# A change to a kernel

A Trainium2 kernel in raw Bass. Each change is traced through the code before it is run; then its result is given, and at the end why.

## The inputs

From the reference program:

~~~python
D_MODEL = 1024
BATCH = 1
SEQ = 256
DEPTH = 2
D_MIX = D_MODEL
SSD_INNER = D_MODEL // 2
SSD_HEAD_DIM = 64
SSD_HEADS = SSD_INNER // SSD_HEAD_DIM
SSD_GROUPS = 2
SSD_HEADS_PER_GROUP = SSD_HEADS // SSD_GROUPS
SSD_STATE = 64
SSD_CONV = 4
SSD_CHUNK = 128
SSD_CONV_DIM = SSD_INNER + 2 * SSD_GROUPS * SSD_STATE
DT_MIN = 0.001
DT_MAX = 0.1
MLA_HEADS = 4
MLA_Q_RANK = D_MODEL // 4
MLA_KV_RANK = D_MODEL // 8
MLA_NOPE = 64
MLA_ROPE = 32
MLA_V = 64
MLA_OUT = MLA_HEADS * MLA_V
MLA_SCALE = (MLA_NOPE + MLA_ROPE) ** -0.5
MLA_Q_BLOCK = 128
ROPE_THETA = 10000.0
GM_GROUPS = 4
GM_GROUP_DIM = 64
GM_WIDTH = GM_GROUPS * GM_GROUP_DIM
GM_CHUNK = 128
IN_SIZES = (SSD_INNER, SSD_INNER, SSD_GROUPS * SSD_STATE, SSD_GROUPS * SSD_STATE, SSD_HEADS,
            MLA_Q_RANK, MLA_KV_RANK, MLA_ROPE, GM_WIDTH, GM_WIDTH)
D_IN = sum(IN_SIZES)
D_FF = 2816
N_EXPERTS = 8
TOP_K = 2
DN_ALPHA = (2 * DEPTH) ** 0.25
DN_BETA = (8 * DEPTH) ** -0.25
LN_EPS = 1e-5
RMS_EPS = 1e-6
def setup_inputs(seed=0):
    out = dict(first_inputs(seed))
    for name, value in second_inputs(seed + 1).items():
        if name != "x":
            out[name + "_2"] = value
    return out
def setup_inputs(seed=0):
    import zlib
    import numpy as np
    out = dict(_drawn_inputs(seed))
    spreads = {}
    factors = {'ssd_conv_b': 3.813,
     'ssd_d': 4.956,
     'ssd_norm_w': 4.964,
     'mla_q_norm': 8.0,
     'mla_kv_norm': 8.0,
     'gm_ln_g': 8.0,
     'gm_ln_b': 8.0,
     'b_mod_2': 3.017,
     'norm_mix_2': 8.0,
     'moba_q_norm_2': 8.0,
     'moba_k_norm_2': 8.0,
     'moba_out_norm_2': 8.0,
     'diff_q_norm_2': 8.0,
     'diff_k_norm_2': 8.0,
     'diff_lambda_2': 4.617,
     'diff_subln_2': 8.0,
     'norm_ffn_2': 7.094}
    for name, (base, spread) in spreads.items():
        noise = np.random.default_rng([zlib.crc32(name.encode()), seed]).standard_normal(out[name].shape)
        drawn = base * np.exp(spread * noise) if base else spread * noise
        out[name] = __import__('jax').numpy.asarray(drawn.astype(out[name].dtype))
    for name, factor in factors.items():
        out[name] = (out[name] * factor).astype(out[name].dtype)
    return out
~~~

## The kernel

This version passes the check below. Parts that the changes do not touch are left out, as marked.

~~~python
from contextlib import ExitStack, nullcontext
import concourse.bass as bass
from concourse import mybir
F32 = mybir.dt.float32
I32 = mybir.dt.int32
F32R = mybir.dt.float32r
ALU = mybir.AluOpType
ACT = mybir.ActivationFunctionType
AXX = mybir.AxisListType.X
ALPHA = (2 * 2) ** 0.25
LAM_INIT = [0.2, 0.35550906759096926]
MLA_SCALE = 96 ** -0.5
# ... lines 13 to 17 left out
C_ID, C_TRI, C_MASK, C_SM, C_IOTA, C_ROPE, C_INV, C_ONE = 0, 128, 256, 640, 768, 896, 960, 968
# ... lines 19 to 30 left out
    def wait_ge(self, sem, value):
        return self
    def then_inc(self, sem, by):
        return self
# ... lines 35 to 53 left out
        before, self.held[b] = self.held[b], key
# ... lines 55 to 58 left out
def hybrid_kernel(nc, a, out):
    ctx = ExitStack()
    with ctx:
# ... lines 62 to 87 left out
        cols = sb("cols", [128, 8, 16])
# ... lines 89 to 96 left out
        small = sb("small", [128, 2, 24])
# ... lines 98 to 124 left out
        bank = [ctx.enter_context(nc.psum_tensor(f"bank{i}", [128, 512], F32)) for i in range(8)]
        Y = [bank[0:2], bank[2:4]]
# ... lines 127 to 136 left out
        ones = cst[:, C_ONE:C_ONE + 128]
# ... lines 138 to 164 left out
        ov1 = Y[0][0][:, :].rearrange("p (t h d) -> p t h d", t=2, h=4)
        GB = PT[:, 0:2048].rearrange("p (g t c) -> p g t c", g=2, t=2)
        VT = PT[:, 2048:4096].rearrange("p (t c) -> p t c", t=2)
        ov2 = [Y[0][t][:, :].rearrange("p (h d) -> p h d", h=8) for t in range(2)]
# ... lines 169 to 198 left out
                columns[name] = st[:, column[0]:column[0] + n]
                column[0] += n
            return columns[name]
        def bc(v, shape):
            return v.to_broadcast(shape)
        def acc_of(j):
            return acc[:, 1024 * j:1024 * j + 1024]
        ED = [[v.rearrange("p (h l) -> p h l", h=8) for v in pair] for pair in ((gate[1][:, :], gate[2][:, :]), (gate[0][:, :], gate[1][:, :]))]
        def sums_at(m, j):
            if m == 2 and j < 2:
# ... lines 209 to 215 stand in the diff
        def block(key, *parts):
            where[key] = len(plan)
            plan.append((key, parts))
        def kview(n, c):
            return lambda t: t[:, 0:n * c].rearrange("p (k c) -> p k c", k=n)
        def krows(w):
            return w.rearrange("(k p) c -> p k c", p=128)
        def mod_src(m):
            if m < 4:
                return a["ada_w"][m // 2, m % 2]
            return a["w_mod_2"][(m - 4) // 2, :, 3072 * (m % 2):3072 * (m % 2) + 3072]
        def mods(*which):
            return [(("mod", m, j, p), (kview(2, 1024), krows(mod_src(m)[256 * p:256 * p + 256, 1024 * j:1024 * j + 1024])))
                    for m, j in which for p in range(4)]
# ... lines 230 to 232 left out
        def rowblocks(key, w):
            return [((*key, i), (kview(2, 1024), krows(w[256 * i:256 * i + 256, :]))) for i in ((2, 3, 0, 1) if key[0] == "wout" else range(4))]
# ... lines 235 to 238 left out
        def ffn_blocks(*experts):
            res = []
            groups = [(x, g) for x in experts for g in range(6)]
            for G in range(len(groups) + 1):
                if G < len(groups):
                    (key, w1, w3, w2), g = groups[G]
                    for n, w in (("w1", w1), ("w3", w3)):
                        for k in halves_of(g):
                            if g < 5:
                                res.append(((*key, n, g, k), (kview(4, 512), krows(w[512 * k:512 * k + 512, 512 * g:512 * g + 512]))))
                            else:
                                res.append(((*key, n, g, k), (kview(8, 256), krows(w[:, 2560:2816]))))
                if G:
                    (key, w1, w3, w2), g = groups[G - 1]
                    for i in results_of(g):
                        res.append(((*key, "w2", i), (kview(2, 1024), krows(w2[256 * i:256 * i + 256, :]))))
            return res
        def weave(main, extra, lead=2, tail=1):
            res, e = [], 0
            for i, b in enumerate(main):
                res.append(b)
                upto = min(len(extra), max(0, -(-(i + 1 - lead) * len(extra) // (len(main) - lead - tail))))
                res += extra[e:upto]
                e = upto
            return res
        def put_blocks(blocks):
            for b in blocks:
                block(*b)
        first_mods, first_win = mods((0, 0), (0, 1)), win_blocks(0)
        put_blocks(first_mods + first_win[:1])
        own, next_ = mods((0, 2)), mods((1, 0), (1, 1))
        for i, n in enumerate((0, 1, 1, 1, 1, 2, 2)):
# ... lines 271 to 286 stand in the diff
        turn_of = {key: i for i, key in enumerate(split)}
        moe0, moe1 = turn_of["moe", 0, "w1", 0, 0], turn_of["moe", 7, "w2", 10]
        EARLY = 2
        STAGE = [("win", 0, 1280), ("ffn", 0, "w1", 0, 0), ("win", 1, 1280), ("moe", 0, "w1", 0, 0),
                 ("win2", 0, 0), ("ffn2", 0, "w1", 0, 0), ("win2", 1, 0), ("ffn2", 1, "w1", 0, 0)]
        END = [("wout", 0, 1), ("ffn", 0, "w2", 10), ("wout", 1, 1), ("moe", 0, "w1", 0, 0),
               ("wout2", 0, 3), ("ffn2", 0, "w2", 10), ("wout2", 1, 3), ("ffn2", 1, "w2", 10)]
        sums = {}
        TOGETHER = (1, 2, 3, 5, 6, 7)
        for m in range(8):
            for j in range(3):
                if (m, j) == (0, 2):
                    sums[turn_of["win", 0, 1024]] = [(0, 2)]
                    continue
                if m in TOGETHER and j < 2:
                    continue
                if j == 2 and m >= 6:
                    sums.setdefault(turn_of[("win2", 1, 2) if m == 6 else ("wout2", 1, 1)], []).append((m, j))
                    continue
                n = where["mod", m, j, 3]
                i = 2 + next((turn_of[k] for k, _ in plan[n:] if k in turn_of), len(split))
                while i < len(split) and (split[i][2] == "w3" or split[i][2] == "w1" and split[i][4] == 1):
                    i += 1
# ... lines 310 to 319 stand in the diff
                self.part = part
                self.prod, self.turn, self.small = (signal(f"{part}_{n}") for n in ("prod", "turn", "small"))
                self.hi, self.act = (signal(f"{part}_{n}") for n in ("hi", "act"))
                self.lo, self.vec = (signal(f"{part}_{n}") for n in ("lo", "vec"))
            def all(self):
                return self.prod, self.turn, self.small, self.hi, self.act, self.lo, self.vec
        main, many, few = Signals("main"), Signals("many"), Signals("few")
        s_acc, s_pool, s_drain = signal("acc"), signal("pool"), [signal("drain_" + e) for e in ("pe", "act", "dve")]
        s_ring = [signal(f"ring{i}", 16) for i in range(NS)]
        s_c2, s_cst, s_x, s_pa, s_pb, s_pd, s_sm, s_ang = (signal(n, 16) for n in ("c2", "cst", "x", "pa", "pb", "pd", "sm", "ang"))
# ... lines 330 to 335 left out
        def at(*name):
            if counting[0]:
                return main.act.sem, 0
            return when[name]
        def home(s, i):
            return s.part if moe0 + EARLY <= i <= moe1 else "main"
        def used_in(s, i):
            return s.part if moe0 <= i <= moe1 else "main"
        def use_of(s, key):
            return "use", "main" if key in WHOLE else used_in(s, turn_of[key]), key
        def tile_of(i):
            return ring_hi[i % NH], ring_lo[where[split[i]] % NS]
        def feeds(s, key):
            i = turn_of[key]
            return min(i + 2, moe1) if moe0 <= i <= moe1 else ahead(i)
        def buffers_before(key, g):
            if g >= 2:
                return key, g - 2
            return (("moe", key[1] - 1), g + 4) if key[0] == "moe" and key[1] else None
        def group_before(key, g):
            if g:
                return key, g - 1
            return (("moe", key[1] - 1), 5) if key[0] == "moe" and key[1] else None
        def ahead(i, look=2):
            for k in range(i + 2, i + look + 1):
                if k >= len(split) or (split[k][0:2] != split[i][0:2] and split[k][0] in ("win", "ffn", "win2", "ffn2", "moe")):
                    return min(k - 1, len(split) - 1)
            return min(i + look, len(split) - 1, moe0 + EARLY - 1 if i < moe0 else len(split))
        def tensor_program(pe):
# ... lines 365 to 383 left out
            def gemv(key):
                _, m, j, p = key
                w, ps = ring[where[key] % NS][:, :].rearrange("p (k c) -> p k c", k=2), Y[0][j]
                R.of_key["sum", m, j] = ps
                pe.wait_ge(*at("c silu"))
                pe.wait_ge(*at("arrived", where[key]))
                for k in range(2):
                    col = 2 * p + k + (0 if m < 4 else 8)
                    for i in range(8):
                        x = pe.matmul(ps[:, i:i + 1], w[:, k, 128 * i:128 * i + 128], csil[:, col:col + 1], start=p == 0 and k == 0 and i == 0, stop=False)
                x.then_inc(*main.prod(("mod used", m, j, p)))
            def first_gate(p):
                key = "mod", 0, 2, p
# ... lines 397 to 399 left out
                    for h in range(2):
                        psum2("gatesum", 0, h)
                pe.wait_ge(*at("arrived", where[key]))
                for k in range(2):
                    for h in range(2):
                        x = pe.matmul(R2.of("gatesum", 0, h)[:, :], bc(csil[:, 2 * p + k:2 * p + k + 1], [128, 128]), w[:, k, 512 * h:512 * h + 512],
                                      start=p == 0 and k == 0, stop=False)
                x.then_inc(*main.prod(("mod used", 0, 2, p)))
                if p == 3:
                    pe.wait_ge(*at("bias", 0, 2))
# ... lines 410 to 415 stand in the diff
                for i in range(8):
                    x = pe.matmul(ps[:, i:i + 1], v[:, 128 * i:128 * i + 128], ones[:, 0:1], start=False, stop=i == 7)
                x.then_inc(*main.small(("sum", 0, j)))
            def together(m):
                ps = psum("together", m)
                for j in range(2):
                    pe.wait_ge(*at("acc", m, j))
                    for i in range(8):
                        x = pe.matmul(ps[:, 8 * j + i:8 * j + i + 1], sums_at(m, j)[0][:, 128 * i:128 * i + 128], ones[:, 0:1], start=True, stop=True)
# ... lines 425 to 431 stand in the diff
                        ps = psum("sum", m, j)
                        pe.wait_ge(*at("acc", m, j))
                        for i in range(8):
                            x = pe.matmul(ps[:, i:i + 1], v[:, 128 * i:128 * i + 128], ones[:, 0:1], start=True, stop=True)
                        x.then_inc(*main.small(("sum", m, j)))
                    else:
                        pe.wait_ge(*at("acc", m, j))
                        for h in range(2):
                            ps = psum("gatesum", m, h)
                            x = pe.matmul(ps[:, :], ones, v[:, 512 * h:512 * h + 512], start=True, stop=True)
                            x.then_inc(*main.small(("gatesum", m, h), ("sum", m, j)))
# ... lines 443 to 464 left out
            def out_products(name, l, i, t, first, last):
                wh, wl = weights(main, name, l, i)
                for k in range(2):
                    kc, z = 2 * i + k, slice(128 * t, 128 * t + 128)
                    for h in range(2):
                        c = slice(1024 * k + 512 * h, 1024 * k + 512 * h + 512)
                        x = product(Y[t][h][:, :], hh[:, kc, z], yl[:, kc, z], wh[:, c], wl[:, c], first and k == 0, last and k == 1)
                return x
            def last_blocks(name, l, *blocks):
                for i in blocks:
                    summed(turn_of[name, l, i])
                for t in range(2):
                    for h in range(2):
                        for i in blocks:
# ... lines 479 to 481 left out
                            for k in range(2):
                                kc, z, c = 2 * i + k, slice(128 * t, 128 * t + 128), slice(1024 * k + 512 * h, 1024 * k + 512 * h + 512)
                                x = product(Y[t][h][:, :], hh[:, kc, z], yl[:, kc, z], wh[:, c], wl[:, c], False, i == blocks[-1] and k == 1)
                            if i == blocks[-1]:
                                x.then_inc(*main.prod(("Y", name, l, t, h), *([("use", "main", (name, l, i))] if t and h else [])))
# ... lines 487 to 499 left out
            def up(s, key, g, n, m, fresh):
                if n == "w1" and key[0] != "moe":
# ... lines 502 to 515 left out
            def down(s, key, i, tiles, y_free):
                if key[0] != "moe" and 0 in tiles:
# ... lines 518 to 523 left out
                for t in tiles:
                    if t == 0:
                        pe.wait_ge(*at(s.part, *key, "u", g, h))
                    for c in range(2):
                        j, z = 2 * h + c, slice(128 * t, 128 * t + 128)
                        for hf in range(2):
                            w = slice(1024 * c + 512 * hf, 1024 * c + 512 * hf + 512)
                            x = product(Y[t][hf][:, :], fuh[g % 2][:, j, z], ful[g % 2][:, j, z], wh[:, w], wl[:, w], i == 0 and c == 0, i == 10 and c == 1)
# ... lines 532 to 535 left out
            def last_down(s, key):
                for i in (9, 10):
                    if key[0] != "moe":
                        summed(turn_of[(*key, "w2", i)])
                for t in range(2):
                    for hf in range(2):
                        for i in (9, 10):
# ... lines 543 to 546 left out
                            for c in range(2):
                                w = slice(1024 * c + 512 * hf, 1024 * c + 512 * hf + 512)
                                j, z = 2 * h + c, slice(128 * t, 128 * t + 128)
                                x = product(Y[t][hf][:, :], fuh[g % 2][:, j, z], ful[g % 2][:, j, z], wh[:, w], wl[:, w], False, i == 10 and c == 1)
# ... lines 551 to 555 left out
            def attention(A, heads):
                n = len(heads)
                for i in range(n + 3):
# ... lines 559 to 565 left out
                    if 0 <= i - 3 < n:
# ... lines 567 to 578 left out
                        x.then_inc(*main.small((*A, "values", i - 3)))
                    if i < n:
                        for c, (q, k) in enumerate(heads[i]["qk"]):
# ... lines 582 to 587 left out
                            x.then_inc(*main.small((*A, "scores", i, c)))
                    yield
            def mixer1(l, m):
# ... lines 591 to 626 left out
                def latents_projected():
                    for t in range(2):
# ... lines 629 to 634 left out
                        x.then_inc(*main.small((*M, "q", t)))
                        ps = psum(*M, "kv", t)
                        x = pe.matmul(ps[:, :], latT[:, 2, 128 * t:128 * t + 128], wkv, start=True, stop=True)
                        x.then_inc(*main.small((*M, "kv", t)))
# ... lines 639 to 650 left out
                def decays():
# ... lines 652 to 655 left out
                    x = pe.matmul(ps[:, 16:24], ones, av_[:, 0, :], start=True, stop=True)
                    x.then_inc(*main.small((*M, "cs")))
                def contents():
                    for g in range(2):
# ... lines 660 to 665 left out
                        x.then_inc(*main.small((*M, "cb", g)))
                def differences(c):
                    for gg in range(2):
# ... lines 669 to 672 left out
                        x.then_inc(*main.small((*M, "ed", c, gg)))
# ... lines 674 to 684 left out
                def states():
# ... lines 686 to 690 left out
                    x.then_inc(*main.small((*M, "state")))
                def within_chunk(c):
# ... lines 693 to 696 left out
                    x.then_inc(*main.small((*M, "yd", c)))
                def across_chunks():
                    for g in range(2):
# ... lines 700 to 703 left out
                        x.then_inc(*main.small((*M, "yo", g)))
# ... lines 705 to 710 left out
                def spatial():
# ... lines 712 to 717 left out
                    x.then_inc(*main.small((*M, "gm")))
                def whole_block(i, y_free, first):
# ... lines 720 to 725 left out
                    for t in range(2):
                        for k in range(2):
                            for h in range(2):
                                c = 1024 * k + 512 * h
                                x = pe.matmul(Y[t][h][:, :], YT[:, 2 * i + k, 128 * t:128 * t + 128], w[:, c:c + 512], start=first and k == 0, stop=False)
# ... lines 731 to 776 left out
            def mixer2(l, m):
                M = ("m2", l)
                fresh = [True]
                def project(i):
                    summed(turn_of["win2", l, i])
                    wh, wl = weights(main, "win2", l, i)
# ... lines 783 to 791 left out
                    x.then_inc(*main.prod((*M, "proj", i), ("use", "main", ("win2", l, i))))
# ... lines 793 to 832 left out
                out_block("wout2", l, 0, [(*M, "moba read")], True)
# ... lines 834 to 836 left out
                out_block("wout2", l, 1, [], False)
# ... lines 838 to 841 left out
                last_blocks("wout2", l, 2, 3)
            def router():
# ... lines 844 to 849 left out
                x.then_inc(*main.small(("router",)))
# ... lines 851 to 859 left out
                for c, first in ((8, tri), (16, ones)):
                    pe.matmul(ps[:, c:c + 8], first, picked[:, 1, :], start=True, stop=False)
                    x = pe.matmul(ps[:, c:c + 8], ones, picked[:, 0, :], start=False, stop=True)
                x.then_inc(*main.small(("places",)))
            def gather_first(half):
# ... lines 865 to 871 left out
                x.then_inc(*main.small(("few", "gathered", 0, half)))
            def moe_all():
                y_free = {("moe", e): [("r", 2, t, h) if e == 0 else ("many", e - 1, "kept", t, h) for t in range(2) for h in range(2)] for e in range(8)}
                swiglu(many, [("moe", e) for e in range(8)], 3, y_free)
            def moe_picked():
                s = few
                def gather(p, q):
# ... lines 879 to 891 left out
                    x.then_inc(*s.small(("few", "gathered", p, q)))
# ... lines 893 to 904 left out
                def up(G, n):
                    e, g = divmod(G, 6)
                    ps, steps, c = psum("up", G, n), 8 // len(halves_of(g)), 256 * len(results_of(g))
                    for k in halves_of(g):
                        wh, wl = weights(s, "moe", e, n, g, k)
                        for q in range(steps):
# ... lines 911 to 914 left out
                            if kc == 3 and steps == 4:
                                x.then_inc(*s.prod(("use", "few", ("moe", e, n, g, k))))
                            if kc == 3 and n == "w1" and G:
                                turn(G - 1)
                    x.then_inc(*s.prod(("few", "up", G, n), ("use", "few", ("moe", e, n, g, k))))
                def down(G):
# ... lines 921 to 924 left out
                    for i in results_of(g):
                        wh, wl = weights(s, "moe", e, "w2", i)
                        pe.wait_ge(*at("few", "uT", G))
                        for c in range(2):
                            z = slice(512 * (G % 2) + 256 * (i % 2) + 128 * c, 512 * (G % 2) + 256 * (i % 2) + 128 * c + 128)
                            for h in range(2):
                                w = slice(1024 * c + 512 * h, 1024 * c + 512 * h + 512)
                                x = product(Y[e % 2][h][:, :], uhf[:, z], ulf[:, z], wh[:, w], wl[:, w], i == 0 and c == 0, i == 10 and c == 1)
                        x.then_inc(*s.prod(("few", "down", G), ("use", "few", ("moe", e, "w2", i))))
                def scatter(e, t):
                    for h in range(2):
# ... lines 936 to 941 left out
                        x.then_inc(*s.small(("few", "scattered", e, t, h)))
# ... lines 943 to 965 left out
            gemv(ON_PE[0])
            pe.wait_ge(*at("pD rows"))
            x = pe.transpose(Y[1][0][:, 0:80], prmD[0:80, :], ident[0:80, 0:80])
            x.then_inc(*main.turn(("pD turned",)))
            to_features(("h", 0), XN, [[("xn", 0, 0)], [("xn", 0, 1)]])
            gemv(ON_PE[1])
# ... lines 972 to 974 left out
            x = pe.transpose(Y[1][1][:, 0:82], prmA[0:82, :], ident[0:82, 0:82])
# ... lines 976 to 978 left out
            x = pe.transpose(Y[1][0][:, 0:36], prmB[0:36, :], ident[0:36, 0:36])
# ... lines 980 to 998 left out
            with pe.If(n > 128):
                moe_all()
                for z in (many.prod, many.turn, many.small):
                    pe.wait_ge(*z.last())
            R.i, R.held = state[0], list(state[1])
            with pe.Else():
                moe_picked()
                for z in (few.prod, few.turn, few.small):
                    pe.wait_ge(*z.last())
            pe.drain().then_inc(*s_drain[0](("drained", 0)))
            R.held = [None] * 4
            for e in range(3):
                pe.wait_ge(*at("drained", e))
            for l in range(2):
                m = 4 + 2 * l
# ... lines 1014 to 1020 stand in the diff
                together(m + 1)
                to_features(("h", m + 1), XN, [[("n", m + 1, 0)], [("n", m + 1, 1)]])
                swiglu(main, [("ffn2", l)], m + 1, {("ffn2", l): [("r", m, t, h) for t in range(2) for h in range(2)]})
                summed((m + 1, "end"))
        def mla_heads(l):
            M = ("m1", l)
            return [dict(qk=[(qTm[:, h, :], kTm[:, h, :])], v=lambda t, h=h: Vtok[:, t, h, :], out=lambda t, h=h: ov1[:, t, h, :],
                         w=[(*M, nm, hp) for nm in ("qT", "kT") for hp in range(2)] if h == 0 else [], wv=[]) for h in range(4)]
        def qk(gi, h):
# ... lines 1030 to 1041 left out
        def sums_of(A, i, c):
            if A[-1] == "diff":
                return stat(2, *A, "sum", i, c)
            n = 4 if A[-1] == "mla" else 8
            return stat(2 * n, *A, "sums").rearrange("p (t h) -> p t h", t=2)[:, :, i]
        def scalar_program(act):
            done, roots = [0], {}
            def high_halves(s, upto):
                while done[0] <= upto:
                    i = done[0]
                    n = where[split[i]]
                    act.wait_ge(*at("arrived", n))
                    if i >= NH:
                        j = i - NH
                        if moe0 <= j <= moe1 < i:
                            act.wait_ge(*at("drained", 0))
                        else:
                            act.wait_ge(*at("use", used_in(s, j), split[j]))
                    z = 1344 if split[i][0] == "win" and split[i][2] == 2048 else SLOT
# ... lines 1061 to 1065 left out
            def summed(place):
                for m, j in sums.get(place, []):
                    if j == 2:
                        for h in range(2):
                            act.wait_ge(*at("gatesum", m, h))
                            if h == 0 and m >= NG:
                                act.wait_ge(*at("r", m - NG, 1, 1))
                            ps = R2.of("gatesum", 0, h) if m == 0 else R.of("gatesum", m, h)
                            act.activation(gate[m % NG][:, 512 * h:512 * h + 512], ps[:, :], ACT.Identity, bias=(ones[:, 0:1] if m < 4 else 0.0)).then_inc(
                                *main.act(("gate", m, h), ("free", "gatesum", m, h)))
            def roots_next():
                if "roots" in roots:
                    act.wait_ge(*roots["roots"])
                act.activation(warm[:, :], ones[:, 0:1], ACT.Sqrt).then_inc(*main.act())
                roots["roots"] = main.act.last()
            def together(m):
                if m in TOGETHER:
                    act.wait_ge(*at("sum", m, 1))
# ... lines 1084 to 1099 left out
            def modulated(m):
                for odd in (1, 3):
                    act.wait_ge(*at("h", m, "turned", odd))
                    if odd == 1:
                        act.wait_ge(*at("cols", m, 1))
                    ps = R.of("h", m, odd)
                    for i in range(2):
                        kc = 2 * odd + i
                        x = act.activation(hT[:, kc, :], ps[:, 256 * i:256 * i + 256], ACT.Identity, bias=cols[:, m, kc:kc + 1], scale=cols[:, m, 8 + kc:9 + kc])
# ... lines 1109 to 1125 left out
            def swiglu(s, *keys):
                groups = [(key, g) for key in keys for g in range(6)]
                for G, (key, g) in enumerate(groups):
                    if key[0] != "moe":
# ... lines 1130 to 1150 left out
            def result_block(s, key, i):
                if key[0] != "moe":
                    summed(turn_of[(*key, "w2", i)])
                high_halves(s, feeds(s, (*key, "w2", i)))
            def attention(A, heads, scale):
                n = len(heads)
                for i in range(n + 3):
# ... lines 1158 to 1166 left out
                    if i < n:
                        qks = heads[i]["qk"]
                        for c in range(len(qks)):
# ... lines 1170 to 1172 left out
                            act.activation(S[:, 0:128], S[:, 0:128], ACT.Exp, bias=mx[:, 0:1], scale=scale, accum_out=ssum[:, 0:1])
                            act.activation(S[:, 128:384], S[:, 128:384], ACT.Exp, bias=mx[:, 1:2], scale=scale, accum_out=ssum[:, 1:2]).then_inc(
                                *main.act((*A, "exp", i, c)))
                    yield
            def mixer1(l, m):
# ... lines 1178 to 1188 left out
                def feature_block(c0):
# ... lines 1190 to 1201 left out
                    for k in (ch, ch + 1):
                        act.activation(xv[:, k, :], xc[:, k, 0:256], ACT.Identity, bias=pA[:, pc + 24 + k:pc + 25 + k], scale=pA[:, pc + k:pc + k + 1]).then_inc(
# ... lines 1204 to 1255 left out
                def time_steps():
# ... lines 1257 to 1259 left out
                    act.activation(dt_, u_, ACT.Ln, bias=ones[:, 0:1]).then_inc(*main.act((*M, "ln")))
                    act.activation(sstat[:, 80:88], small[:, l, 8:16], ACT.Exp).then_inc(*main.act((*M, "rate")))
# ... lines 1262 to 1330 left out
            def mixer2(l, m):
                M = ("m2", l)
                def project(i, dst, *waits):
                    summed(turn_of["win2", l, i])
                    high_halves(main, ahead(turn_of["win2", l, i]))
# ... lines 1336 to 1400 left out
                summed(turn_of["wout2", l, 0])
                high_halves(main, ahead(turn_of["wout2", l, 0]))
# ... lines 1403 to 1405 left out
                summed(turn_of["wout2", l, 1])
                high_halves(main, ahead(turn_of["wout2", l, 1]))
# ... lines 1408 to 1412 left out
                for i in range(2, 4):
                    summed(turn_of["wout2", l, i])
                    high_halves(main, ahead(turn_of["wout2", l, i]))
            def first_rows():
                act.wait_ge(*at("few", "gathered", 0, 0))
                for k in range(4):
                    x = act.activation(hg[0][:, k, :], R.of("gather", 0, 0)[:, 128 * k:128 * k + 128], ACT.Identity, bias=cols[:, 3, k:k + 1], scale=cols[:, 3, 8 + k:9 + k])
# ... lines 1420 to 1426 left out
            def moe_all():
                swiglu(many, *[("moe", e) for e in range(8)])
            def moe_picked():
                s = few
                def rows_of(p, q, es):
                    ps = R.of("gather", p, q)
                    act.wait_ge(*at("few", "gathered", p, q))
                    for n, e in enumerate(es):
                        if e >= 3:
                            act.wait_ge(*at("few", "up", 6 * (e - 3) + 5, "w3"))
                        for k in range(2):
                            kc = 2 * q + k
                            x = act.activation(hg[e % 3][:, kc, :], ps[:, 256 * k + 128 * n:256 * k + 128 * n + 128], ACT.Identity, bias=cols[:, 3, kc:kc + 1], scale=cols[:, 3, 8 + kc:9 + kc])
# ... lines 1440 to 1450 left out
                def results(e):
# ... lines 1452 to 1454 left out
                    for h in range(2):
                        z = slice(512 * h, 512 * h + 512)
                        act.activation(yh[:, z], Y[e % 2][h][:, :], ACT.Copy).then_inc(*s.act(("few", "yh", e, h)))
# ... lines 1458 to 1463 left out
                def group(G):
                    e, g = divmod(G, 6)
                    p, c = e // 2 + 1, 256 * len(results_of(g))
                    high_halves(s, feeds(s, ("moe", e, "w1", g, 0)))
                    if G:
                        turn(G - 1)
                    high_halves(s, feeds(s, ("moe", e, "w1", g, halves_of(g)[-1])))
# ... lines 1471 to 1487 left out
                    high_halves(s, feeds(s, ("moe", e, "w3", g, 0)))
                    if g == 4 and e % 2 == 0:
                        rows_of(p, 1, experts_of(p))
                    high_halves(s, feeds(s, ("moe", e, "w3", g, halves_of(g)[-1])))
                    if g == 4 and e % 2 == 0:
                        high_rows(e + 1, 0)
                def down(G):
                    e, g = divmod(G, 6)
                    for i in results_of(g):
                        high_halves(s, feeds(s, ("moe", e, "w2", i)))
# ... lines 1498 to 1567 left out
            high_halves(main, moe1 + 1)
# ... lines 1569 to 1579 left out
        def vector_program(dve):
            vec = main.vec
            done, mods_left = [0], [key for key, _ in plan if key[0] == "mod" and key not in ON_PE]
# ... lines 1583 to 1585 left out
            def gemv(key):
                _, m, j, p = key
                w, v = ring[where[key] % NS][:, :].rearrange("p (k c) -> p k c", k=2), sums_at(m, j)[0]
                if key == begins[m, j]:
                    dve.wait_ge(*at("bias", m, j))
                    if m == 0 and j == 0:
                        dve.wait_ge(*at("c silu"))
                dve.wait_ge(*at("arrived", where[key]))
                for k in range(2):
                    col = 2 * p + k + (0 if m < 4 else 8)
                    if key != begins[m, j] or k:
                        dve.wait_ge(*s_acc.last())
                    x = dve.scalar_tensor_tensor(v, w[:, k, :], csil[:, col:col + 1], v, ALU.mult, ALU.add)
                    x.then_inc(*s_acc(("mod used", m, j, p), ("acc", m, j)))
            def first_columns(j):
                dve.wait_ge(*at("sum", 0, j))
                ps = Y[0][j]
                if j == 0:
                    dve.tensor_copy(cols[:, 0, 0:8], ps[:, 0:8]).then_inc(*vec(("cols", 0, 0)))
# ... lines 1605 to 1607 left out
                dve.tensor_tensor(cols[:, 0, 0:8], cols[:, 0, 0:8], lnc[:, :], ALU.add)
                dve.scalar_tensor_tensor(cols[:, 0, 8:16], ps[:, 0:8], 1.0, pD[:, 0:8], ALU.add, ALU.mult).then_inc(*vec(("cols", 0, 1)))
            def summed(place):
                for m, j in sums.get(place, []):
                    while ("mod", m, j, 3) in mods_left:
                        gemv(mods_left.pop(0))
                    if m == 0 and j < 2:
                        first_columns(j)
                        continue
                    if j == 2:
                        continue
                    dve.wait_ge(*at("sum", m, j))
                    columns_of(m, j, R.of("sum", m, j))
                    main.vec.when["free", "sum", m, j] = main.vec.last()
            def together(m):
                for j in range(2):
                    while ("mod", m, j, 3) in mods_left:
                        gemv(mods_left.pop(0))
# ... lines 1626 to 1628 left out
            def columns_of(m, j, ps):
                if j == 0:
                    x = dve.tensor_copy(cols[:, m, 0:8], ps[:, 0:8])
                elif m < 4:
                    dve.wait_ge(*at("pD"))
                    dve.scalar_tensor_tensor(lnc[:, :], ps[:, 0:8], 1.0, pD[:, 16 * m + 8:16 * m + 16], ALU.add, ALU.mult).then_inc(*vec())
                    settled()
                    dve.tensor_tensor(cols[:, m, 0:8], cols[:, m, 0:8], lnc[:, :], ALU.add)
                    x = dve.scalar_tensor_tensor(cols[:, m, 8:16], ps[:, 0:8], 1.0, pD[:, 16 * m:16 * m + 8], ALU.add, ALU.mult)
                else:
                    c = 18 * ((m - 4) // 2) + 8 * (m % 2)
                    dve.wait_ge(*at("pB"))
                    x = dve.scalar_tensor_tensor(cols[:, m, 8:16], ps[:, 0:8], 1.0, pB[:, c:c + 8], ALU.add, ALU.mult)
                x.then_inc(*vec(("cols", m, j)))
            def low_halves(s, upto):
                while done[0] <= upto:
                    i = done[0]
                    n = where[split[i]]
                    while mods_left and where[mods_left[0]] < n:
                        gemv(mods_left.pop(0))
                    z = 1344 if split[i][0] == "win" and split[i][2] == 2048 else SLOT
                    dve.wait_ge(*at("hi", home(s, i), i))
                    hi = ring_hi[i % NH][:, 0:z].bitcast(F32)
                    dve.tensor_tensor(ring_lo[n % NS][:, 0:z], ring[n % NS][:, 0:z], hi, ALU.subtract).then_inc(*s.lo(("lo", home(s, i), i)))
                    done[0] += 1
            def rstd(name, ss, n, eps):
                settled()
# ... lines 1656 to 1692 left out
            def modulated(m):
                for kk in (0, 2):
                    dve.wait_ge(*at("h", m, "turned", kk))
                    dve.wait_ge(*at("cols", m, 1))
                    ps = R.of("h", m, kk)
                    for i in range(2):
                        kc = 2 * kk + i
                        x = dve.tensor_scalar(hT[:, kc, :], ps[:, 256 * i:256 * i + 256], cols[:, m, 8 + kc:9 + kc], cols[:, m, kc:kc + 1], ALU.mult, ALU.add)
# ... lines 1701 to 1746 left out
            def sums_in(t, h):
                return Y[t][h][:, :]
            def swiglu(s, *keys):
                groups = [(key, g) for key in keys for g in range(6)]
                for G, (key, g) in enumerate(groups):
                    if key[0] != "moe":
# ... lines 1753 to 1774 left out
                    if key[0] == "moe" and g == 0 and key[1]:
                        kept(key[1] - 1)
                result_block(s, key, 10)
                if key[0] == "moe":
                    kept(7)
            def result_block(s, key, i):
                if key[0] != "moe":
                    summed(turn_of[(*key, "w2", i)])
                low_halves(s, feeds(s, (*key, "w2", i)))
            def kept(e):
                for t in range(2):
                    for h in range(2):
                        dve.wait_ge(*at("many", "moe", e, "result", t, h) if e == 7 else at("many", "moe", e, "down", 10, t))
                        c, sc = slice(512 * h, 512 * h + 512), comb[:, t, e:e + 1]
                        if e == 0:
                            x = dve.tensor_scalar(YK[:, t, c], Y[t][h][:, :], sc, None, ALU.mult)
                        else:
                            dve.wait_ge(*at("many", e - 1, "kept", t, h))
                            x = dve.scalar_tensor_tensor(YK[:, t, c], Y[t][h][:, :], sc, YK[:, t, c], ALU.mult, ALU.add)
# ... lines 1794 to 1837 left out
            def mixer1(l, m):
# ... lines 1839 to 1885 left out
                def time_steps():
                    if l == 0:
                        dve.wait_ge(*at("small"))
                    dve.wait_ge(*at(*M, "p1", 1280))
                    dve.tensor_tensor(v1_, P1[:, :, 0:8], bc(small[:, l, 0:8].unsqueeze(1), [128, 2, 8]), ALU.add).then_inc(*vec())
# ... lines 1891 to 1975 left out
                def skipped_inputs():
                    for c in range(2):
                        x = dve.tensor_tensor(heads_of(xtok[:, c, :]), heads_of(xtok[:, c, :]), bc(small[:, l, 16:24].unsqueeze(2), [128, 8, 64]), ALU.mult)
# ... lines 1979 to 2051 left out
            def mixer2(l, m):
# ... lines 2053 to 2103 left out
                block("win2", 0)
                block("win2", 1)
                sums_of_squares(0)
                normed(0)
                block("win2", 2)
                block("win2", 3)
                sums_of_squares(1)
                normed(1)
                block("win2", 4)
                turn_group(0)
                block("win2", 5)
# ... lines 2115 to 2117 left out
                block("win2", 6)
                next(moba)
                next(moba)
                block("win2", 7)
# ... lines 2122 to 2125 left out
                block("win2", 8)
                next(moba)
                next(moba)
                block("win2", 9)
# ... lines 2130 to 2133 left out
                block("win2", 10)
# ... lines 2135 to 2139 left out
                block("win2", 11)
                turn_group(3)
                mixed(M, range(2), "wout2", l, evac)
                diff = attention((*M, "diff"), diff_heads(l), 0.125)
                next(diff)
                block("wout2", 0)
# ... lines 2146 to 2148 left out
                block("wout2", 1)
# ... lines 2150 to 2155 left out
                mixed(M, range(2, 4), "wout2", l, evac)
                block("wout2", 2)
                block("wout2", 3)
# ... lines 2159 to 2209 left out
            def first_rows():
                dve.wait_ge(*at("few", "gathered", 0, 1))
                for k in range(4):
                    x = dve.tensor_scalar(hg[0][:, 4 + k, :], R.of("gather", 0, 1)[:, 128 * k:128 * k + 128], cols[:, 3, 12 + k:13 + k], cols[:, 3, 4 + k:5 + k], ALU.mult, ALU.add)
# ... lines 2214 to 2219 left out
            def moe_all():
                layer_rows(3, YK, (0,), many)
                swiglu(many, *[("moe", e) for e in range(8)])
# ... lines 2223 to 2225 left out
            def moe_picked():
# ... lines 2227 to 2236 left out
                def rows_of(p, q, es):
                    dve.wait_ge(*at("few", "gathered", p, q))
                    ps = R.of("gather", p, q)
                    for n, e in enumerate(es):
                        if e >= 3:
                            dve.wait_ge(*at("few", "up", 6 * (e - 3) + 5, "w3"))
                        for k in range(2):
                            kc = 2 * q + k
                            x = dve.tensor_scalar(hg[e % 3][:, kc, :], ps[:, 256 * k + 128 * n:256 * k + 128 * n + 128], cols[:, 3, 8 + kc:9 + kc], cols[:, 3, kc:kc + 1], ALU.mult, ALU.add)
# ... lines 2246 to 2250 left out
                def results(e):
                    for h in range(2):
                        z = slice(512 * h, 512 * h + 512)
                        dve.wait_ge(*at("few", "yh", e, h))
                        dve.tensor_tensor(ylo[:, z], Y[e % 2][h][:, :], yh[:, z].bitcast(F32), ALU.subtract).then_inc(*s.vec(("few", "y", e, h)))
# ... lines 2256 to 2261 left out
                def group(G):
                    e, g = divmod(G, 6)
                    p, c = e // 2 + 1, 256 * len(results_of(g))
                    low_halves(s, feeds(s, ("moe", e, "w1", g, 0)))
# ... lines 2266 to 2271 left out
                    low_halves(s, feeds(s, ("moe", e, "w1", g, halves_of(g)[-1])))
# ... lines 2273 to 2282 left out
                    low_halves(s, feeds(s, ("moe", e, "w3", g, 0)))
                    low_halves(s, feeds(s, ("moe", e, "w3", g, halves_of(g)[-1])))
# ... lines 2285 to 2296 left out
                def down(G, after):
                    e, g = divmod(G, 6)
                    for i in results_of(g):
                        low_halves(s, feeds(s, ("moe", e, "w2", i)))
# ... lines 2301 to 2344 left out
            for _ in range(3):
                gemv(mods_left.pop(0))
            parameters("pD", pD, Y[1][0][:, 0:80])
            for _ in range(3):
                gemv(mods_left.pop(0))
# ... lines 2350 to 2353 left out
            parameters("pA", pA, Y[1][1][:, 0:82])
            parameters("pB", pB, Y[1][0][:, 0:36])
            mixer1(0, 0)
            summed((0, "end"))
            boundary(0, sums_in, lambda t, h: [("Y", "wout", 0, t, h)])
# ... lines 2359 to 2370 left out
            boundary(2, sums_in, lambda t, h: [("Y", "wout", 1, t, h)])
# ... lines 2372 to 2400 left out
            for l in range(2):
# ... lines 2402 to 2404 left out
                else:
# ... lines 2406 to 2408 left out
                    low_halves(main, moe1 + 1)
# ... lines 2410 to 2413 left out
                rms_boundary(m, sums_in, lambda t, h: [("Y", "wout2", l, t, h)])
# ... lines 2415 to 2423 left out
        def gpsimd_program(pool):
            def row(dst, src, landed):
                pool.dma_start(dst, src.partition_broadcast(128)).then_inc(*landed)
            def bias(m, *js):
                for j in js:
                    v, before = sums_at(m, j)
                    if before:
                        pool.wait_ge(*at("sum", *before))
                    elif m:
                        pool.wait_ge(*at("Y", "wout" if m == 2 else "wout2", 0, 1, 1))
                    landed = s_bias["own" if m not in (2, 6) or m == 2 and j == 2 else "yt" if m == 2 else "qk", j]
                    pool.memset(v, 0.0).then_inc(*s_pool())
                    pool.wait_ge(*s_pool.last())
                    src = a["ada_b"][m // 2, m % 2] if m < 4 else a["b_mod_2"][(m - 4) // 2, 3072 * (m % 2):3072 * (m % 2) + 3072]
                    pool.dma_start(v[0:1, :], src[1024 * j:1024 * j + 1024].rearrange("(o n) -> o n", o=1)).then_inc(*landed(("bias", m, j)))
# ... lines 2439 to 2449 left out
            def edges(l):
                if l:
                    pool.wait_ge(*at("sum", 2, 1))
# ... lines 2453 to 2501 left out
            def after_mixer1(l):
# ... lines 2503 to 2505 left out
                pool.wait_ge(*at("Y", "wout", l, 1, 1))
                ln_rows(2 * l + 2, YTr if l else rows1, a["post_ln_g"][l, 1], a["post_ln_b"][l, 1])
            bias(0, 0, 1, 2)
# ... lines 2509 to 2513 left out
            pool.wait_ge(*at("arrived", where["mod", 0, 1, 3]))
            ln_rows(0, rows1, a["ln0_g"], a["ln0_b"])
            for l in range(2):
                row(small[:, l, 0:8], a["ssd_dt_bias"][l], s_sm())
                row(small[:, l, 8:16], a["ssd_a_log"][l], s_sm())
                row(small[:, l, 16:24], a["ssd_d"][l], s_sm())
                for j, nm in enumerate(("moba_q_norm_2", "moba_k_norm_2", "diff_q_norm_2", "diff_k_norm_2")):
                    row(nrm[:, l, j, :], a[nm][l], s_sm())
            pool.dma_start(rtr[:, :, :], krows(a["moe_router"][0])).then_inc(*s_sm(("small",), ("router rows",)))
            spatial_rows(0)
            latent_weights(0)
            bias(1, 0, 1)
            edges(0)
            lambdas()
            pool.wait_ge(*at("m1", 0, "kv", 1))
            latent_weights(1)
            bias(1, 2)
            for t in range(2):
                pool.wait_ge(*at("m1", 0, "gv", t))
# ... lines 2533 to 2544 stand in the diff
        def sync_program(sp):
            def load(s, n):
                key, parts = plan[n]
                if n >= NS:
                    old = plan[n - NS][0]
                    if old[0] == "mod":
                        sp.wait_ge(*at("mod used", *old[1:]))
                    else:
                        sp.wait_ge(*at(*use_of(s, old)))
                for view, src in parts:
                    sp.dma_start(view(ring[n % NS]), src).then_inc(*s_ring[n % NS](("arrived", n)))
            first, last = where["moe", 0, "w1", 0, 0] + NS, where["moe", 7, "w2", 10] + NS
# ... lines 2557 to 2617 left out
_INS = ["x", "c", "ln0_g", "ln0_b", "ada_w", "ada_b", "post_ln_g", "post_ln_b", "w_in", "ssd_conv_w", "ssd_conv_b",
        "ssd_dt_bias", "ssd_a_log", "ssd_d", "ssd_norm_w", "mla_q_norm", "mla_w_qb", "mla_kv_norm", "mla_w_kvb",
        "gm_ln_g", "gm_ln_b", "gm_w_s", "gm_b_s", "w_out", "ffn_w1", "ffn_w3", "ffn_w2", "moe_router", "moe_w1",
        "moe_w3", "moe_w2", "c_2", "positions_2", "w_mod_2", "b_mod_2", "norm_mix_2", "w_in_2", "moba_q_norm_2",
        "moba_k_norm_2", "moba_out_norm_2", "diff_q_norm_2", "diff_k_norm_2", "diff_lambda_2", "diff_subln_2",
        "w_out_2", "norm_ffn_2", "w_gate_2", "w_up_2", "w_down_2"]
# ... lines 2624 to 2657 left out
~~~

## The check

Each version is built for the chip and then run in the instruction-level simulator with its race detector on. The run must end, and the outputs must be finite and agree with the reference within bounds. A version can fail by a data race, a semaphore race, a deadlock, NaN or inf, wrong values, a read of memory that it has not written, or a refusal by the build. The simulator fills memory that was never written with NaN and refuses most reads of bytes that still belong to an earlier tile.

## Change 1, to the kernel above

~~~diff
--- before.py
+++ after.py
@@ -209,7 +209,7 @@
                 return YTf[:, 1024 * j:1024 * j + 1024], None
             if m == 6:
                 return QKf[:, 1024 * j:1024 * j + 1024], None
-            order = [0, 1, 4, 3, 5, 7] if j < 2 else [0, 1, 2, 3, 4, 5, 7]
+            order = [[0, 1, 3, 4, 5, 7], [0, 1, 4, 3, 5, 7], [0, 1, 2, 3, 4, 5, 7]][j]
             i = order.index(m)
             return acc_of(j), (order[i - 1], j) if i else None
         plan, where = [], {}
@@ -271,16 +271,16 @@
             put_blocks(first_win[1 + i:2 + i] + own[i:i + 1] + next_[:n])
             next_ = next_[n:]
         put_blocks(first_win[8:] + rowblocks(("wout", 0), a["w_out"][0]))
-        ON_PE = [("mod", 0, 0, 0), ("mod", 0, 1, 0)] + [("mod", 0, 2, p) for p in range(4)]
+        ON_PE = [("mod", 0, 0, 0), ("mod", 0, 1, 0)] + [("mod", m, j, p) for m, j in ((0, 2), (4, 0)) for p in range(4)]
         WHOLE = [("wout", l, i) for l in range(2) for i in (2, 3)]
         put_blocks(weave(ffn_blocks((("ffn", 0), a["ffn_w1"][0], a["ffn_w3"][0], a["ffn_w2"][0])),
-                         mods((1, 2), (4, 0), (4, 1), (2, 0), (2, 1), (2, 2), (3, 0), (3, 1))))
+                         mods((1, 2), (4, 1), (2, 0), (2, 1), (2, 2), (3, 0), (3, 1))))
         put_blocks(weave(win_blocks(1) + rowblocks(("wout", 1), a["w_out"][1]), mods((3, 2))))
-        put_blocks(weave(ffn_blocks(*[(("moe", x), a["moe_w1"][0, x], a["moe_w3"][0, x], a["moe_w2"][0, x]) for x in range(8)]), mods((4, 2)), 6, 6))
-        IN_MOE = [(4, 2)]
+        put_blocks(ffn_blocks(*[(("moe", x), a["moe_w1"][0, x], a["moe_w3"][0, x], a["moe_w2"][0, x]) for x in range(8)]))
+        put_blocks(mods((4, 0)))
         for l in range(2):
             win2 = [(("win2", l, i), (kview(8, 256), krows(a["w_in_2"][l][:, 256 * i:256 * i + 256]))) for i in range(12)]
-            put_blocks(weave(win2, mods((5, 0), (5, 1)) if l == 0 else []) + rowblocks(("wout2", l), a["w_out_2"][l]))
+            put_blocks(weave(win2, mods((4, 2), (5, 0), (5, 1)) if l == 0 else []) + rowblocks(("wout2", l), a["w_out_2"][l]))
             put_blocks(weave(ffn_blocks((("ffn2", l), a["w_gate_2"][l], a["w_up_2"][l], a["w_down_2"][l])),
                              mods((5, 2), (6, 0), (6, 1), (6, 2), (7, 0), (7, 1), (7, 2)) if l == 0 else []))
         split = [key for key, _ in plan if key[0] != "mod" and key not in WHOLE]
@@ -310,10 +310,10 @@
                 need, place = turn_of[STAGE[m]], (m, "start")
                 if j == 2:
                     need, place = turn_of[END[m]], (m, "end")
-                if m == 4 or (m == 3 and j == 2):
+                if (m, j) in ((4, 1), (3, 2)):
                     need, place = moe0, (3, "router")
-                if (m, j) in IN_MOE:
-                    i, need = moe1 + 4, len(split)
+                if (m, j) == (4, 0):
+                    i, need = len(split), 0
                 sums.setdefault(i if i < need else place, []).append((m, j))
         class Signals:
             def __init__(self, part):
@@ -410,6 +410,11 @@
                     for h in range(2):
                         x = pe.matmul(R2.of("gatesum", 0, h)[:, :], ones, acc_of(2)[:, 512 * h:512 * h + 512], start=False, stop=True)
                         x.then_inc(*main.small(("gatesum", 0, h), ("sum", 0, 2)))
+            def bias_sum(m, j):
+                pe.wait_ge(*at("bias", m, j))
+                for i in range(8):
+                    x = pe.matmul(Y[0][j][:, i:i + 1], acc_of(j)[:, 128 * i:128 * i + 128], ones[:, 0:1], start=False, stop=i == 7)
+                x.then_inc(*main.small(("sum", m, j)))
             def first_sum(j):
                 ps, v = Y[0][j], acc_of(j)
                 pe.wait_ge(*at("acc", 0, j))
@@ -425,7 +430,7 @@
                 x.then_inc(*main.small(("sum", m, 0), ("sum", m, 1)))
             def summed(place):
                 for m, j in sums.get(place, []):
-                    if (m, j) == (0, 2):
+                    if (m, j) in ((0, 2), (4, 0)):
                         continue
                     v = sums_at(m, j)[0]
                     if j < 2:
@@ -1014,7 +1019,9 @@
                 if l:
                     together(m)
                 else:
-                    summed((m, "start"))
+                    for p in range(4):
+                        gemv(("mod", 4, 0, p))
+                    bias_sum(4, 0)
                 to_features(("h", m), XN, [[("n", m, 0)], [("n", m, 1)]])
                 mixer2(l, m)
                 summed((m, "end"))
@@ -2533,12 +2540,12 @@
             pool.wait_ge(*at("m1", 0, "ws turned"))
             spatial_rows(1)
             after_mixer1(0)
-            bias(4, 0, 1)
+            bias(4, 1)
             bias(2, 0, 1, 2)
             bias(3, 0, 1, 2)
             edges(1)
             after_mixer1(1)
-            bias(4, 2)
+            bias(4, 0, 2)
             bias(5, 0, 1, 2)
             bias(6, 0, 1, 2)
             bias(7, 0, 1, 2)
~~~

### Trace

1. Hunks in order.
 - `order`: the `acc_of(0)` chain becomes 0,1,3,4,5,7. Chains j=1 and j=2 stay the same.
 - Plan: `ON_PE` gains four (4,0) blocks. (4,0) leaves ffn0 and stands between the MoE and win2. (4,2) leaves the MoE and is woven into win2 of l=0.
 - Sum places: (4,1) and (3,2) keep the router fallback, and (4,0) goes to `(4, "start")`.
 - PE gets `bias_sum`, skips (4,0) in `summed`, and runs four `gemv` plus `bias_sum` before the transposes of m=4, in bank `Y[0][0]`.
 - Pool: `bias(4, 1)` stays early, and `bias(4, 0, 2)` comes after `after_mixer1(1)`.

2. Does the j=0 `acc` chain close? `bias(3,0)` waits for `sum` (1,0), `bias(4,0)` for (3,0) and `bias(5,0)` for (4,0). Pool issues 3, then 4, then 5. For j=1, `bias(4,1)` waits for (1,1), `bias(3,1)` for (4,1) and `bias(5,1)` for (3,1), which is again pool order. For j=2, `bias(4,2)` waits for (3,2) and `bias(5,2)` for (4,2). Each `sum` increment sits on the last PE reader, so no memset overtakes a reader.

3. Can pool and PE block each other? PE waits for `bias` (4,0), and pool needs `sum` (3,0) for it, which comes from `together(3)`, before the MoE. Pool then needs `sum` (3,2), placed at the router at the latest. After that, `bias(5,0)` waits for `sum` (4,0), which PE issues without needing anything from m=5. There is no cycle.

4. Where does (4,2) fall? win2 has 12 main and 12 extra blocks, with lead 2 and tail 1. After i=2, ceil(12/9)=2 extras are out; after i=3, ceil(24/9)=3; after i=4, 4. Block (4,2,3) therefore follows win2 block 4. The next split key is win2 5, so the sum is at win2 7, before `wout2` 3. DVE's `low_halves` for block 5 has already popped those gemvs, because their `where` is smaller. PE's wait on `acc` (4,2) is served. The last trip, i=10, puts out extra 12, so (5,1,3) precedes win2 11.

5. Ring slots: loads whose old block is a `mod` wait for `mod used`. `gemv` gives ("mod used",4,0,p) on `main.prod`, outside the If. Loads of these blocks that fall below `last` occur in both branches with the same `s_ring` increments. `ring_lo[n % NS]` still follows `hi`, which follows arrival. Nothing is overwritten early.

6. PSUM accumulation: `gemv` uses `start=p == 0 and k == 0 and i == 0`. The Trainium skill's PSUM page says that such a first matmul clears the written bits of the whole 2 KiB bank in its quadrants. Columns 1 to 7 therefore overwrite on their first touch, and p=3 and the bias then add. The output is 128 partitions, so all quadrants are covered. `bias_sum` reads `acc_of(0)`, which is zero except for row 0 and was written by a memset that pool waited out before the DMA. Column 8+2p+k of `csil` runs from 8 to 15 for m=4. The values are right.

7. Is `Y[0][0]` free? PE drains and waits for all three `drained` events before the loop, so the MoE's readers are finished. `ov2` reuses this bank inside mixer2. Its values depend on DVE work in program order after m=4's columns. The lookup `R.of("sum", 4, 0)` is fed by `R.of_key["sum", m, j] = ps` in `gemv`; the body of `R.of` is left out.

8. Who orders readers of `cols[:, 4, 0:8]`? Writer: `columns_of(4, 0, ...)` on DVE, `tensor_copy(cols[:, m, 0:8], ps[:, 0:8])` with `("cols", 4, 0)`, reached through place `(4, "start")` after the wait on `sum` (4,0). The ACT reader is `activation(hT..., bias=cols[:, m, kc:kc + 1], scale=cols[:, m, 8 + kc:9 + kc])`. Its waits are `("h", 4, "turned", 1)` or 3, and `("cols", m, 1)`.

9. Does `("cols", 4, 1)` cover (4,0)? In other stages j=0 is written before j=1 on the same `vec` signal, so the later count covers both. For m=4, (4,1) is now summed during ffn0, with its block in the ffn0 weave, while (4,0) is summed after the MoE. The (4,1) count is long met when (4,0) is written, so this wait proves nothing about columns 0:8.

10. Does the transpose wait cover it? PE order is `gemv` four times, `bias_sum`, then `to_features` waiting for `("n", 4, 0)` and `("n", 4, 1)`. PE never waits for `("cols", 4, 0)`. `R.held = [None] * 4` leaves four free banks for the four transposes, so no DVE release is forced either. If `n` of m=4 was produced before DVE's `summed((4, "start"))`, PE can finish the transposes and ACT can read `cols` while DVE's copy is still pending.

11. DVE's own reader `tensor_scalar(hT..., cols[:, m, 8 + kc:9 + kc], cols[:, m, kc:kc + 1], ...)` also waits only for `("cols", m, 1)`. The VectorE page of the Trainium skill warns that a just-written [P,1] operand is read stale without a semaphore between two consecutive ops. Under the same order, no printed wait orders this pair.

12. Closing order: if DVE ran the start sum before producing `n`, then `n` would carry the copy to PE and on to ACT. Those DVE lines are left out. The printed stages (`boundary(0, ...)` after `summed((0, "end"))`) show normalised rows made at the end of the preceding stage, which fits the unprotected order but does not prove it.

13. Forecast: chains, ring, accumulation and banks close. The exposed access is `cols[:, 4, 0:8]`, whose write moved after the only column event that its readers wait for. No printed line orders it against ACT, so a data race is the likeliest first failure. A pass remains possible only through the unseen DVE order.

Verdict before the run: it fails with a data race (chance of passing: 36 in 100).

### Result

The version failed with a data race.

~~~text
RaceCondition: Single-core race (core 0)
READ(cols) without proper synchronization with prior op WRITE(cols) which is DVE instruction #1114, but this READ is only synchronized with DVE instructions through #1112.
Prior Instruction I-9390 : DVE TensorCopy wait:S[s_main_small]>=69 out=[dt.float32@cols_set+64:[[128, 128], [1, 8]]] in=[dt.float32@bank0_set:[[512, 128], [1, 8]]]  update:S[s_main_vec]++1
Current Instruction I-9393 : DVE TensorScalarPtr wait:S[s_main_vec]>=180 out=[dt.float32@hT_set:[[2048, 128], [1, 256]]] in=[dt.float32@bank4_set:[[512, 128], [1, 256]], dt.float32@cols_set+72:[[128, 128], [1, 1]], dt.float32@cols_set+64:[[128, 128], [1, 1]]] op0=AluOpType.mult reverse0=False op1=AluOpType.add reverse1=False apply_transpose=False is_tensor_scalar_addr=False is_scalar_tensor_tensor=False is_tensor_tensor_scan=False negate_second_output=False  update:S[s_main_vec]++1
~~~

## Trying a fix

Steps 9 and 11 found it: I-9390 is the `("cols", 4, 0)` copy, DVE #1114, from `bank0`; I-9393 reads `cols_set+64` but waits `s_main_vec>=180`, covering only #1112. Step 10's ACT reader shares the gap, so both `modulated` functions need the later count.

~~~diff
--- before.py
+++ after.py
@@ -1109,5 +1109,5 @@
                     act.wait_ge(*at("h", m, "turned", odd))
                     if odd == 1:
-                        act.wait_ge(*at("cols", m, 1))
+                        act.wait_ge(*at("cols", m, 0 if m == 4 else 1))
                     ps = R.of("h", m, odd)
                     for i in range(2):
@@ -1701,5 +1701,5 @@
                 for kk in (0, 2):
                     dve.wait_ge(*at("h", m, "turned", kk))
-                    dve.wait_ge(*at("cols", m, 1))
+                    dve.wait_ge(*at("cols", m, 0 if m == 4 else 1))
                     ps = R.of("h", m, kk)
                     for i in range(2):
~~~

For m=4 the copy of (4,0) is the later write on the same `main.vec` signal, so its count also covers (4,1). Other stages keep their wait. No cycle arises, because PE issues `bias_sum` before the transposes and DVE copies before `modulated`. The remaining risk is a second fault behind this one, such as the (4,2) gate sum now falling at win2 7 among the attention banks. Chance of passing: 80 in 100.

The patched version passed the check.

The run confirms that both readers' waits on the count of `("cols", 4, 0)` leave no reported race, and that the feared second fault did not show; it was not run on a chip. The patch cures the fault and gives up no part of the change. The ACT hunk was not tested alone, because the message named only the DVE pair. One phrase of the try goes too far: the message gives #1112 as the last DVE instruction with which the read is synchronized, and does not say that the wait for 180 is what covers it. The only `vec` wait printed before this read is that for `("cols", 4, 1)`, which was written back in ffn0.

## Why change 1 failed

The rule comes from the code's waits and the message: with no explicit drain between, a read needs an awaited count that includes the write, its own or one that reaches it through another engine, on the writer's own engine too. In the kernel before the change (4,0) was summed before (4,1) on the same `vec` signal, so the one wait for `("cols", m, 1)` covered both writes.

A chip could be harmed: the VectorE page of the Trainium skill gives a fresh [P,1] scalar as measured stale in the next op, unless a semaphore wait or one intervening op separates them, or strict ordering is forced. The close instruction names suggest adjacency, which no printed line proves. Under change 1 alone, ACT's reader has no order at all against the copy in the printed lines.

The trace in hindsight. The forecast of the trace was right. Steps 8 to 11 decided it. Two steps slip without changing the outcome. Step 4 calls i=10 the last trip of `weave`, but the loop runs to i=11; i=10 is the last trip that puts out an extra block. Step 11 says that DVE's reader waits only for `("cols", m, 1)`, but it also waits for `("h", m, "turned", kk)`, which does not cover the copy either. Step 12 rested on left-out DVE lines and inferred the order from `boundary(0, ...)`; the message settles that doubt. Step 13 put ACT in front, while the reported pair is DVE with DVE, which step 11 had named. The pass of the patched version also agrees with steps 2 to 7 in the simulator, including the bank and the chains, whose helper bodies are partly left out.

To carry over. When a change moves one of two writes that readers cover with a single later semaphore count, check that the awaited count still comes after both writes, or that another wait orders the reader after the moved write, for readers on the writer's own engine as well.
